# A change to a kernel

A Trainium2 kernel in Tile for eight cores. Each change is traced through the code before it is run; then its result is given, and at the end why.

## The inputs

From the reference program:

~~~python
D_MODEL = 1024
BATCH = 1
SEQ = 512
DEPTH = 2
N_A_LAYERS = DEPTH // 2
N_B_LAYERS = DEPTH - N_A_LAYERS
EPS = 1e-6
NEG_INF = -1e30
GDN_QK_HEADS = 8
GDN_V_HEADS = 16
GDN_HEAD_DIM = 128
GDN_QK_DIM = GDN_QK_HEADS * GDN_HEAD_DIM
GDN_V_DIM = GDN_V_HEADS * GDN_HEAD_DIM
GDN_CONV_DIM = 2 * GDN_QK_DIM + GDN_V_DIM
GDN_IN_DIM = GDN_CONV_DIM + GDN_V_DIM + 2 * GDN_V_HEADS
GDN_CONV_WIDTH = 4
GDN_CHUNK = 64
SWA_Q_HEADS = 16
SWA_KV_HEADS = 4
SWA_GROUP = SWA_Q_HEADS // SWA_KV_HEADS
SWA_HEAD_DIM = 64
SWA_WINDOW = 128
SWA_BLOCK = 128
REL_BUCKETS = 32
REL_MAX_DISTANCE = 128
D_FF = 2816
FFN_CONV_WIDTH = 3
kernel_name = 'hybrid_gdn_swa_yoco'
_drawn_inputs = setup_float32
def setup_float32(seed: int = 0) -> dict:
    key = jax.random.key(0)
    ks = jax.random.split(key, 24)
    f32 = jnp.float32
    def nrm(k, shape, scale):
        return jax.random.normal(k, shape, f32) * scale
    def gain(k, shape):
        return 1.0 + 0.02 * jax.random.normal(k, shape, f32)
    dt = jnp.exp(jax.random.uniform(ks[5], (N_A_LAYERS, GDN_V_HEADS), f32,
                                    minval=math.log(1e-3), maxval=math.log(1e-1)))
    return {
        'x': nrm(ks[0], (BATCH, SEQ, D_MODEL), 1.0),
        'a_norm_w': gain(ks[1], (N_A_LAYERS, D_MODEL)),
        'a_w_in': nrm(ks[2], (N_A_LAYERS, D_MODEL, GDN_IN_DIM), D_MODEL ** -0.5),
        'a_conv_w': nrm(ks[3], (N_A_LAYERS, GDN_CONV_WIDTH, GDN_CONV_DIM), GDN_CONV_WIDTH ** -0.5),
        'a_a_log': jnp.log(jax.random.uniform(ks[4], (N_A_LAYERS, GDN_V_HEADS), f32,
                                              minval=1.0, maxval=16.0)),
        'a_dt_bias': dt + jnp.log(-jnp.expm1(-dt)),
        'a_out_norm_w': gain(ks[6], (N_A_LAYERS, GDN_HEAD_DIM)),
        'a_w_out': nrm(ks[7], (N_A_LAYERS, GDN_V_DIM, D_MODEL), GDN_V_DIM ** -0.5),
        'kv_norm_w': gain(ks[8], (D_MODEL,)),
        'w_kv': nrm(ks[9], (D_MODEL, 2 * SWA_KV_HEADS * SWA_HEAD_DIM), D_MODEL ** -0.5),
        'b_norm_w': gain(ks[10], (N_B_LAYERS, D_MODEL)),
        'b_w_q': nrm(ks[11], (N_B_LAYERS, D_MODEL, SWA_Q_HEADS * SWA_HEAD_DIM), D_MODEL ** -0.5),
        'b_sinks': nrm(ks[12], (N_B_LAYERS, SWA_Q_HEADS), 0.5),
        'b_w_o': nrm(ks[13], (N_B_LAYERS, SWA_Q_HEADS * SWA_HEAD_DIM, D_MODEL),
                     (SWA_Q_HEADS * SWA_HEAD_DIM) ** -0.5),
        'rel_bias_table': nrm(ks[14], (REL_BUCKETS, SWA_Q_HEADS), 0.5),
        'ffn_norm_w': gain(ks[15], (DEPTH, D_MODEL)),
        'ffn_w_up': nrm(ks[16], (DEPTH, D_MODEL, 2 * D_FF), D_MODEL ** -0.5),
        'ffn_conv_w': nrm(ks[17], (DEPTH, FFN_CONV_WIDTH, 2 * D_FF), FFN_CONV_WIDTH ** -0.5),
        'ffn_conv_b': nrm(ks[18], (DEPTH, 2 * D_FF), 0.02),
        'ffn_w_down': nrm(ks[19], (DEPTH, D_FF, D_MODEL), D_FF ** -0.5),
        'final_norm_w': gain(ks[20], (D_MODEL,)),
    }
def setup_float32(seed=0):
    import zlib
    import numpy as np
    out = dict(_drawn_inputs(seed))
    spreads = {}
    factors = {'a_out_norm_w': 4.357,
     'kv_norm_w': 8.0,
     'b_norm_w': 8.0,
     'b_sinks': 64.0,
     'ffn_norm_w': 2.879,
     'ffn_conv_b': 3.022,
     'final_norm_w': 8.722}
    for name, (base, spread) in spreads.items():
        noise = np.random.default_rng([zlib.crc32(name.encode()), seed]).standard_normal(out[name].shape)
        drawn = base * np.exp(spread * noise) if base else spread * noise
        out[name] = jnp.asarray(drawn.astype(out[name].dtype))
    for name, factor in factors.items():
        out[name] = (out[name] * factor).astype(out[name].dtype)
    return out
def setup_inputs():
    return {k: jnp.asarray(v).astype(jnp.bfloat16) for k, v in setup_float32(0).items()}
~~~

## The kernel

This version passes the check below. Parts that the changes do not touch are left out, as marked.

~~~python
import math
from contextlib import ExitStack
import ml_dtypes
import numpy as np
import concourse.bass as bass
from concourse import mybir
F32 = mybir.dt.float32
BF = mybir.dt.bfloat16
HF = mybir.dt.float16
ALU = mybir.AluOpType
ACTF = mybir.ActivationFunctionType
AX = mybir.AxisListType
_SH = ("core_a", "core_b", "hbm")
NB = 4
P = 128
EPS = 1e-6
def input_shard_spec():
    return {
        "a_a_log": (None, _SH),
        "a_dt_bias": (None, _SH),
        "a_w_out": (None, None, _SH),
        "b_w_q": (None, None, _SH),
# ... lines 23 to 43 left out
def _masks():
# ... lines 45 to 47 left out
    for lv in range(7):
# ... lines 49 to 56 left out
            sel[base + c, c] = 1.0
    eye = np.eye(128, dtype=np.float32)
    return np.concatenate([eye] + ms, axis=1), np.concatenate([eye, neg_incl, neg_strict, sel], axis=1)
LOG=[]
class _Ev:
    def __init__(self):
        self.t = None
        self.waiters = []
class _Flow:
    LAT = {"PE": 0.22, "DVE": 0.12, "ACT": 0.15, "POOL": 0.15, None: 0.0}
    ENG = ("PE", "DVE", "ACT", "POOL")
    def __init__(self, hints=None):
        self.free = {e: 0.0 for e in self.ENG}
        self.dma = 1.4
        self.table = None
        self.dry = hints is None
        self.hints = hints or {}
        self.notes = {}
        self.q = {e: [] for e in self.ENG + (None,)}
        self.n = self.live = 0
        self.cur = None
    def op(self, e, dur):
        c = self.cur
        if c is None:
            return
        self.notes.setdefault((c["id"], c["k"]), e)
        start = max(self.free[e], c["t"] + (self.LAT[c["e"]] if c["e"] != e else 0.0))
        self.free[e] = c["t"] = start + dur
        c["e"] = e
    def now(self):
        return self.cur["t"] + self.LAT[self.cur["e"]] if self.cur else 0.0
    def transfer(self, lead, dur, tail):
        self.dma = max(self.dma, self.now() + lead) + dur
        return self.dma + tail
    def spawn(self, gen, name, t=None, prio=None):
        if prio is None:
            prio = self.cur["p"] if self.cur else 0.0
        self.live += 1
        c = {"t": self.now() if t is None else t, "e": None, "g": gen, "p": prio, "id": name, "k": 0}
        self.push(c)
    def push(self, c):
        self.n += 1
        c["n"] = self.n
        e = self.hints.get((c["id"], c["k"]))
        self.q[e].append((c["t"] + (self.LAT[c["e"]] if c["e"] != e else 0.0), c))
    def set(self, ev, delay=0.0):
        self.at(ev, self.now() + delay)
    def at(self, ev, t):
        ev.t = t
        for c in ev.waiters:
            if ev.t > c["t"]:
                c["t"], c["e"] = ev.t, None
            self.push(c)
        ev.waiters = []
# ... lines 111 to 125 left out
    def run(self):
        while True:
# ... lines 128 to 137 left out
            if isinstance(y, _Ev):
                if y.t is None:
                    y.waiters.append(c)
                    continue
                if y.t > c["t"]:
                    c["t"], c["e"] = y.t, None
            self.push(c)
        self.cur = None
def _fsz(ap):
    n = 1
    for d in ap.shape[1:]:
        n *= d
    return n
class _Eng:
    def __init__(self, eng, name):
        self._e, self._n, self._f = eng, name, None
    def __getattr__(self, a):
        fn = getattr(self._e, a)
        f, name = self._f, self._n
        def call(*args, **kw):
# ... lines 158 to 164 left out
                    d *= 4
            elif name == "ACT":
                d = 0.06 + n / 1200.0
                tb = {ACTF.Silu: "s", ACTF.Exp: "e", ACTF.Ln: "e"}.get(kw.get("func"), f.table)
                if tb != f.table:
                    f.table = tb
                    d += 1.28
            elif name == "POOL":
                d = 0.5 if kw.get("op") == ALU.pow else 0.1 + n / 420.0
            else:
                srcs = [x for x in list(args) + list(kw.values()) if hasattr(x, "dtype") and hasattr(x, "shape") and x is not o and _fsz(x) > 1]
                fast = o.dtype != F32 and all(x.dtype != F32 and x.space != bass.MemoryType.PSUM for x in srcs)
# ... lines 177 to 181 left out
                d = 0.065 + n / rate
            f.op(name, d)
            if not f.dry or f.cur is None:
                import sys as _s
                r = fn(*args, **kw)
                fr = _s._getframe(1)
                if fr.f_code.co_name in ("mm","pw","zmask"): fr=fr.f_back
                LOG.append((r, name, fr.f_lineno, fr.f_code.co_name, fr.f_locals.get("b"), fr.f_locals.get("l"), fr.f_locals.get("s"), fr.f_locals.get("lv"), f.free[name]-d, d))
                return r
        return call
def kernel(tc, ins, outs):
    nc = tc.nc
    V, S, G, T = _Eng(nc.vector, "DVE"), _Eng(nc.scalar, "ACT"), _Eng(nc.gpsimd, "POOL"), _Eng(nc.tensor, "PE")
    SY = nc.sync
    out = outs[0]
    GROUPS = [list(range(8))]
# ... lines 198 to 203 left out
    rvec_d = nc.dram_tensor("rvec", [2, 384], F32)
    es = ExitStack()
    with es:
# ... lines 207 to 209 left out
        def ctile(shape, dt, name, pool=None):
            return (pool or cp).tile(shape, dt, name=name)
        banks = [pp.tile([P, 512], F32, name=f"bank{i}") for i in range(8)]
        stock = {"bank": banks}
        pools = {}
        ev = {}
        F = None
        def E(*k):
            return ev.setdefault(k, _Ev())
        def acquire(kind):
            p = pools[kind]
            while not p["free"]:
                ev = _Ev()
                p["wait"].append(ev)
                yield ev
            p["free"].sort()
            t, i = p["free"].pop(0)
            if t > F.cur["t"]:
                F.cur["t"], F.cur["e"] = t, None
            return kind, i, p["items"][i]
        def release(tok):
            kind, i, _ = tok
            p = pools[kind]
            p["free"].append((F.now(), i))
            if p["wait"]:
                F.set(p["wait"].pop(0))
        def bview(tok, shape, dt=F32):
            ap = tok[2][:]
            if dt != F32:
                ap = ap.bitcast(dt)
            n = 1
            for d in shape[1:]:
                n *= d
            ap = ap[0:shape[0], 0:n]
            if len(shape) == 3:
                ap = ap.rearrange("p (a b) -> p a b", a=shape[1])
            elif len(shape) == 4:
                ap = ap.rearrange("p (a b c) -> p a b c", a=shape[1], b=shape[2])
            return ap
        def workspace(kind, count, spec, alias=()):
            stock[kind] = []
            for k in range(count):
                d = {n: cp.tile(sh, dt, name=f"{kind}{k}_{n}") for n, (sh, dt) in spec.items()}
                for a, b_ in alias:
                    d[a] = d[b_]
                stock[kind].append(d)
        eo = [ctile([P, 8, 256], HF, f"eo{b}") for b in range(NB)]
        eh = [ctile([P, 8, P], HF, f"eh_{b}") for b in range(NB)]
        er = [ctile([8, P], F32, f"er_{b}") for b in range(NB)]
        ea = [ctile([P, 8, 384], HF, f"ea{b}") for b in range(NB)]
        eat = [eo[b][:, :, 0:P] for b in range(NB)]
        ef = [eo[b][:].bitcast(BF)[:, :, 0:130] for b in range(NB)]
        wout = ctile([P, 16, P], BF, "wout")
        wup = [ctile([P, 8, 736], BF, f"wup{l}") for l in range(2)]
        wdn = [ctile([P, 8, 3, P], BF, f"wdn{l}") for l in range(2)]
        win = ctile([P, 8, 772], BF, "win")
        winf = win[:].rearrange("p a b -> p (a b)")
# ... lines 267 to 289 left out
        dec = {}
# ... lines 291 to 296 left out
        crow = ctile([8, 2, 384], BF, "crow")
        arow = ctile([4, 512], BF, "arow")
        colt = ctile([P, 32], F32, "colt")
        ccol = ctile([P, 6, 8], F32, "ccol")
        acol = ctile([P, 4, 4], F32, "acol")
        h = ctile([P, 512], F32, "h")
        Sst = ctile([P, 2, P], F32, "Sst")
        Sbf = ctile([P, 2, P], HF, "Sbf")
# ... lines 305 to 318 left out
        wfb = ctile([P, P], BF, "wfb")
        bias = ctile([P, 2, 256], F32, "bias")
# ... lines 321 to 328 left out
        ident = c16t[:, 0:128]
        masks = c16t[:, 128:128 + 896].rearrange("p (l i) -> p l i", l=7)
        identf = cf[:, 0:128]
        utri_s = cf[:, 128:256]
        H2 = ([P, 2, P], HF)
        workspace("A", 4, {
            "sz": H2, "qkv": ([P, 4, P], HF), "qd": H2, "ktok": ([P, P], HF), "vb": H2,
            "AT": H2, "Z": H2, "Z0": H2, "Z1": H2, "TU0": ([P, 2, 2, P], HF), "TU1": ([P, 2, 2, P], HF), "X": H2,
            "sn": ([P, 2], F32), "nr2": ([P, 1], F32), "znr": ([P, 2], F32), "rn": ([P, 2], F32), "brn": ([P, 2], F32), "kdr": ([P, 2], F32),
            "qe": ([P, 1], F32), "so": ([P, 2], F32), "sn2": ([P, 2], F32), "rn2": ([P, 2], F32),
        }, alias=(("vn", "Z0"), ("vs", "Z1"), ("t1", "X")))
        workspace("U", 3, {"sg": ([P, 3, P], HF), "ma": ([P, 3 * P], HF)})
        workspace("F", 2, {
            "qT": ([P, P], HF), "s": ([P, 2, 256], F32), "pr": ([P, 2, 256], HF), "pT": ([P, 2, 2, P], HF), "mt": ([P, P], HF),
            "mx": ([P, 2], F32), "nm": ([P, 2], F32), "ds": ([P, 2], F32), "sm": ([P, 2], F32), "es": ([P, 2], F32), "den": ([P, 2], F32),
        })
        workspace("H", 3, {"mh": ([P, P], HF), "sq": ([P, P], BF), "rr": ([1, P], F32), "ms": ([P, 1], F32)})
        workspace("I", 2, {"mf": ([P, 130], BF), "jk": ([P, P], BF), "ss": ([P, 1], F32)})
        workspace("J", 2, {"tot": ([P, 1], F32), "ms": ([P, 1], F32), "rs": ([P, 1], F32)})
        for d in stock["A"]:
            f1 = d["TU1"][:].rearrange("p a b c -> p (a b c)")
            d["sq"] = f1[:, 0:256].bitcast(BF).rearrange("p (a b) -> p a b", a=2)
            d["mo"] = f1[:, 256:512]
        stock["xn"] = [xnb, h[:].bitcast(HF)]
        pid_sp = SY.partition_id()
        kv_off = SY.snap((pid_sp // 2) * 64)
# ... lines 355 to 357 left out
        def dyn(base, mul, n):
            return bass.ds(pid_sp * mul + base, n)
        def ld(o, i, *k, slow=False, q=None):
            n = _fsz(o) * o.shape[0] * (4 if o.dtype == F32 else 2)
            t = F.transfer(1.0, n / 340e3 * (2 if slow else 1) + 0.01, 1.1)
            if not F.dry:
                (q or SY).dma_start(out=o, in_=i)
            for kk in k:
                F.at(E(*kk), t)
        def mm(o, l, r, start=True, stop=True):
            n = _fsz(o)
            if start and n >= 64 and F.cur and F.cur["t"] > 3.0:
                gap = F.cur["t"] + F.LAT[F.cur["e"]] - F.free["PE"] if F.cur["e"] != "PE" else 0.0
                if gap > 0.9 and not F.dry:
                    for _ in range(int((gap - 0.3) * 0.7 / (n / 1950.0))):
                        nc.tensor.matmul(o, warm[:, 0:o.shape[0]], warm[:, 0:n], start=True, stop=True)
            return T.matmul(o, l, r, start=start, stop=stop)
        def colv(i):
            return colt[:, i:i + 1]
        def cw(l, g, t, j):
            return ccol[:, g * 3 + t, l * 3 + j:l * 3 + j + 1]
        def cb_(l, g, t):
            return ccol[:, g * 3 + t, 6 + l:7 + l]
        def pw(o, i):
            return G.tensor_tensor(out=o, in0=i, in1=mhalf[:, 0:o.shape[-1]], op=ALU.pow)
        def send(dst, src, done, parts=False):
            F.op("POOL", 0.1)
            t = F.transfer(0.5, _fsz(src) * 2 * src.shape[0] * 8 / 360e3, 1.3)
            if not F.dry:
                sem = cc.sems[sem_i[0]]
                sem_i[0] += 1
                pat = "R p f -> S (R p) f" if parts else "R p f -> S p R f"
                inc = cc.remote_dma_broadcast_einops(dst, src, remote_sem=sem, repeat=pat)
                cc.wait_inc(sem, inc, acquire=[dst])
            F.at(done, t)
        wv = ins["a_w_in"][0].rearrange("(kt p) c -> p kt c", p=P)
        def loads():
            PQ = nc.gpsimd
# ... lines 396 to 427 left out
        def load_ffn(l):
            wu = ins["ffn_w_up"][l].rearrange("(kt p) c -> p kt c", p=P)
            G.memset(wup[l][:, :, 704:736], 0.0)
            for k in range(0, 8, 2):
                for c in (0, 352):
                    ld(wup[l][:, k:k + 2, c:c + 352], wu[:, k:k + 2, dyn(c * 8, 352, 352)], ("wup", l))
            if l == 0:
                load_dn(0)
        def load_dn(l):
            wd = ins["ffn_w_down"][l].rearrange("(r c) f -> c r f", c=352)
            for r in range(0, 8, 4):
                ld(wdn[l][:, r:r + 4, 0, :], wd[0:128, r:r + 4], slow=True)
                ld(wdn[l][:, r:r + 4, 1, :], wd[128:256, r:r + 4], slow=True)
                ld(wdn[l][0:96, r:r + 4, 2, :], wd[256:352, r:r + 4], ("wdn", l), slow=True)
        def startup():
# ... lines 443 to 447 left out
            V.memset(ones_f[:], 1.0)
            if not F.dry:
                nc.scalar.preload_act_table_set("natural_log_exp_and_others")
            F.table = "e"
            F.op("ACT", 1.28)
            V.memset(conv_in[:, :, 0:3], 0.0)
            G.memset(tab[:], 1.0)
# ... lines 455 to 462 left out
        def gains():
            yield E("rows")
            bk = yield from acquire("bank")
            pr = bview(bk, [P, 32], BF)
            T.transpose(pr[:, 0:19], rows[0:19, :], identb[0:19, 0:19])
            V.tensor_copy(colt[:, 0:19], pr[:, 0:19])
            release(bk)
            F.set(E("cols"))
        def convw():
            yield E("cbf")
            yield E("arow")
            bk = yield from acquire("bank")
            pr = bview(bk, [P, 4, 4], BF)
            for m in range(4):
                T.transpose(pr[:, m, :], arow[:, m * P:(m + 1) * P], identb[0:4, 0:4])
            V.tensor_copy(acol[:], pr)
            release(bk)
            yield
            for m in range(4):
                for j in range(4):
                    V.tensor_scalar(out=diagA[:, m * 4 + j, :], in0=ident, scalar1=acol[:, m, j:j + 1], scalar2=None, op0=ALU.mult)
                yield
            F.set(E("diagA"))
# ... lines 486 to 509 left out
        def decay():
# ... lines 511 to 528 left out
            S.activation(out=ez[:], in_=az[:], func=ACTF.Exp)
            S.activation(out=ea_[:], in_=abias[:, 2:4], func=ACTF.Exp)
            S.activation(out=lz[:], in_=ez[:], func=ACTF.Ln, bias=ones_f[:, 0:1])
            yield
            V.scalar_tensor_tensor(out=sp[:], in0=zf, scalar=0.0, in1=lz[:], op0=ALU.max, op1=ALU.add)
            V.scalar_tensor_tensor(out=g[:].rearrange("p (b h) -> p b h", h=2), in0=sp[:, 8:16].rearrange("p (b h) -> p b h", h=2), scalar=-1.0,
                                   in1=ea_[:].unsqueeze(1).broadcast_to([P, NB, 2]), op0=ALU.mult, op1=ALU.mult)
# ... lines 536 to 547 left out
            yield E("cbf")
            for b in range(NB):
                F.spawn(decay_block(b), ("decay_block", b), prio=-1.0 + 0.1 * b)
            for b in range(NB):
                yield E("dec", b)
                yield E("egr", b)
            yield E("dcol")
            if not F.dry:
                nc.scalar.preload_act_table(ACTF.Silu)
            F.op("ACT", 1.28)
            F.table = "s"
            F.set(E("silu"))
        def decay_block(b):
            g, ngc = dec["g"], dec["ngc"]
            bk = yield from acquire("bank")
            pe = bview(bk, [P, 2, P])
            for hh in range(2):
                mm(pe[:, hh, :], g[:, 2 * b + hh:2 * b + hh + 1].broadcast_to([P, P]), utri_s, True, False)
                mm(pe[:, hh, :], identb, neg_incl, False, True)
            yield
            for hh in range(2):
                S.activation(out=Em[:, 2 * b + hh, :], in_=pe[:, hh, :], func=ACTF.Exp, bias=ngc[:, 2 * b + hh:2 * b + hh + 1])
            release(bk)
            F.set(E("dec", b))
            yield
            if b % 2 == 0:
                bk = yield from acquire("bank")
                pg = bview(bk, [P, 4, P])
                for q in range(4):
                    mm(pg[:, q, :], g[:, 2 * b + q:2 * b + q + 1].broadcast_to([P, P]), utri_s)
                yield
                S.activation(out=egrow[:, 2 * b:2 * b + 4, :], in_=pg, func=ACTF.Exp)
                release(bk)
                F.set(E("egr", b))
                F.set(E("egr", b + 1))
        def decay_cols():
            gc, kd0, egc = dec["gc"], dec["kd0"], dec["egc"]
            yield
            S.activation(out=beta[:], in_=dec["sp"][:, 0:8], func=ACTF.Exp, scale=-1.0)
            S.activation(out=egc[:], in_=gc[:, 0, :], func=ACTF.Exp)
            S.activation(out=egl[:], in_=gc[:, 1, :], func=ACTF.Exp)
            S.activation(out=kdec[:], in_=kd0[:], func=ACTF.Exp)
            V.tensor_scalar(out=negb[:], in0=egc[:], scalar1=-1.0, scalar2=None, op0=ALU.mult)
            F.set(E("dcol"))
        def resid():
            yield E("xs")
            yield E("cbf")
            bk = yield from acquire("bank")
            pxs = bview(bk, [P, NB, P], BF)
            for b in range(NB):
                T.transpose(pxs[:, b, :], xs[:, b, :], identb)
            yield
            V.tensor_copy(h[:], pxs.rearrange("p a b -> p (a b)"))
            release(bk)
            F.set(E("resid"))
        def ffncols():
            yield E("crow")
            bk = yield from acquire("bank")
            pr = bview(bk, [P, 6, 8], BF)
            for g in range(2):
                for t in range(3):
                    T.transpose(pr[:, g * 3 + t, :], crow[:, g, t * P:(t + 1) * P], identb[0:8, 0:8])
            V.tensor_copy(ccol[:], pr)
            release(bk)
            F.set(E("ccol"))
            yield
            yield from make_diag(0)
        def make_diag(l):
            for g in range(2):
                for t in range(3):
                    for j in range(3):
                        G.tensor_scalar(out=diagF[l][:, (g * 3 + t) * 3 + j, :], in0=ident, scalar1=cw(l, g, t, j), scalar2=1.0, op0=ALU.mult, op1=ALU.mult)
                        yield
            F.set(E("diagF", l))
# ... lines 622 to 644 left out
        def late_up():
            for b in range(NB):
                yield E("x", b)
            yield E("resid")
            load_ffn(1)
        def late_dn():
            yield E("bias")
            load_dn(1)
# ... lines 653 to 673 left out
        def zproj(b, w):
            yield E("win", 512)
            bk = yield from acquire("bank")
            pz = bview(bk, [P, 2 * P])
            for kt in range(8):
                mm(pz, xT[:, kt, b * P:(b + 1) * P], win[:, kt, 512:768], kt == 0, kt == 7)
            yield E("silu")
            S.activation(out=w["sz"][:].rearrange("p a b -> p (a b)"), in_=pz, func=ACTF.Silu)
            release(bk)
            F.set(E("z", b))
        def stA(b, w):
            blk = slice(b * P, (b + 1) * P)
# ... lines 686 to 702 left out
            for m in range(4):
                for j in range(4):
                    mm(p2[:, m, :], diagA[:, m * 4 + j, :], conv_in[:, m, b * P + j:b * P + j + P], j == 0, j == 3)
            yield E("silu")
            qkv = w["qkv"]
            S.activation(out=qkv[:], in_=p2, func=ACTF.Silu)
            release(bk)
            yield
            F.spawn(l2n(b, w), ("l2n", b))
# ... lines 712 to 716 left out
            Z = w["Z"]
            for hh in range(2):
                V.scalar_tensor_tensor(out=Z[:, hh, :], in0=pkq[:, 1, :], scalar=w["znr"][:, hh:hh + 1], in1=Em[:, 2 * b + hh, :], op0=ALU.mult, op1=ALU.mult)
            def zmask(lv):
                zl = w["Z%d" % (lv % 2)]
                (V if lv < 2 else G).tensor_tensor(out=zl[:], in0=Z[:], in1=masks[:, lv:lv + 1, :].broadcast_to([P, 2, P]), op=ALU.mult)
                return zl
# ... lines 724 to 726 left out
            V.scalar_tensor_tensor(out=w["AT"][:], in0=pkq[:, 0:1, :].broadcast_to([P, 2, P]), scalar=w["rn"][:, 0:1], in1=Em[:, 2 * b:2 * b + 2, :], op0=ALU.mult, op1=ALU.mult)
            release(bk)
            yield
            TU = None
            for lv in range(7):
                last = lv == 6
                TUn = w["TU%d" % (lv % 2)]
                if lv == 0:
# ... lines 735 to 742 left out
                    release(bk)
                    zl = zmask(1)
                else:
                    bk = yield from acquire("bank")
                    px = bview(bk, [P, 2, P])
                    for hh in range(2):
                        mm(px[:, hh, :], zl[:, hh, :], TU[:, hh, 0, :])
                    yield
                    X = w["X"]
                    S.copy(X[:], px)
                    release(bk)
                    if not last:
                        F.spawn(zm_side(zmask, lv + 1, b), ("zm", b, lv))
                    yield
                    bk = yield from acquire("bank")
                    pty = bview(bk, [P, 2, 2, P])
                    cols = slice(1, 2) if last else slice(0, 2)
                    if not last:
                        mm(pty[:, 0, 0, :], TU[:, 0, 1, :], X[:, 0, :])
                    mm(pty[:, 0, 1, :], X[:, 0, :], TU[:, 0, 1, :])
                    if not last:
                        mm(pty[:, 1, 0, :], ident, TU[:, 1, 0, :], True, False)
                        mm(pty[:, 1, 0, :], TU[:, 1, 1, :], X[:, 1, :], False, True)
                    mm(pty[:, 1, 1, :], ident, TU[:, 1, 1, :], True, False)
                    mm(pty[:, 1, 1, :], X[:, 1, :], TU[:, 1, 1, :], False, True)
                    yield
                    V.tensor_tensor(out=TUn[:, 0, cols, :], in0=pty[:, 0, cols, :], in1=TU[:, 0, cols, :], op=ALU.add)
                    S.copy(TUn[:, 1, cols, :], pty[:, 1, cols, :])
                    release(bk)
                    if not last:
                        yield E("zm", b, lv + 1)
                        zl = w["Z%d" % ((lv + 1) % 2)]
                TU = TUn
                yield
# ... lines 777 to 779 left out
            yield E("z", b)
        def zm_side(zmask, lv, b):
            zmask(lv)
            F.set(E("zm", b, lv))
            yield
        def l2n(b, w):
            qkv = w["qkv"]
            yield E("dcol")
            V.tensor_tensor(out=w["sq"][:], in0=qkv[:, 0:2, :], in1=qkv[:, 0:2, :], op=ALU.mult)
            yield
            bk = yield from acquire("bank")
            pn = bview(bk, [P, 2])
            for c in range(2):
                mm(pn[:, c:c + 1], w["sq"][:, 1 - c, :], ones_bf[:])
            yield
            sn = w["sn"]
            V.tensor_scalar(out=w["nr2"][:], in0=pn[:, 0:1], scalar1=-1.0, scalar2=-EPS, op0=ALU.mult, op1=ALU.add)
            V.reciprocal(out=w["nr2"][:], in_=w["nr2"][:])
            V.tensor_scalar(out=w["znr"][:], in0=beta[:, 2 * b:2 * b + 2], scalar1=w["nr2"][:], scalar2=None, op0=ALU.mult)
            F.set(E("nr2", b))
            V.tensor_scalar(out=sn[:], in0=pn[:, 0:1].broadcast_to([P, 2]), scalar1=EPS, scalar2=None, op0=ALU.add)
            V.tensor_scalar(out=w["qe"][:], in0=pn[:, 1:2], scalar1=128.0 * 128.0 * EPS, scalar2=128.0 * 128.0 * EPS * EPS, op0=ALU.mult, op1=ALU.add)
            release(bk)
            yield
            G.tensor_tensor(out=w["rn"][:], in0=sn[:], in1=pmh[:], op=ALU.pow)
            F.set(E("rk", b))
            F.spawn(ktok_v(b, w), ("ktok", b), prio=10.0 + b)
            yield
# ... lines 808 to 817 left out
            V.tensor_copy(w["ktok"][:], pt[:, 0, :])
# ... lines 819 to 821 left out
            V.tensor_tensor(out=w["qd"][:], in0=egrow[:, 2 * b:2 * b + 2, :], in1=w["qkv"][:, 0:1, :].broadcast_to([P, 2, P]), op=ALU.mult)
            F.set(E("kv", b))
        def stB(b, w):
            U = w["U"]
# ... lines 826 to 833 left out
                    V.scalar_tensor_tensor(out=r[:, hh, :], in0=pks[:, hh, :], scalar=negb[:, 2 * b + hh:2 * b + hh + 1], in1=w["vb"][:, hh, :], op0=ALU.mult, op1=ALU.add)
# ... lines 835 to 875 left out
            V.tensor_tensor(out=t1[:], in0=po, in1=w["sz"][:], op=ALU.mult)
# ... lines 877 to 890 left out
            V.tensor_scalar(out=w["mo"][:].rearrange("p (a b) -> p a b", a=2), in0=pt, scalar1=colv(16), scalar2=None, op0=ALU.mult)
            release(bk)
            send(eo[b][:], w["mo"][:], E("eo", b))
        def post_h(s, b, bk, gain):
            blk = slice(b * P, (b + 1) * P)
            w = yield from acquire("H")
            V.tensor_tensor(out=h[:, blk], in0=bview(bk, [P, P]), in1=h[:, blk], op=ALU.add)
            release(bk)
            if gain is None:
                V.tensor_copy(w[2]["mh"][:], h[:, blk])
            else:
                V.tensor_scalar(out=w[2]["mh"][:], in0=h[:, blk], scalar1=gain, scalar2=None, op0=ALU.mult)
            F.spawn(stats(s, b, w), ("stats", s, b), prio=0.0)
            send(eh[b][:], w[2]["mh"][:], E("eh", s, b))
# ... lines 905 to 935 left out
        def stC(b):
            yield E("resid")
            yield E("wout")
            bk = yield from acquire("bank")
            pc = bview(bk, [P, P])
            for kt in range(16):
                mm(pc, wout[:, kt, :], eo[b][:, kt // 2, (kt % 2) * P:(kt % 2 + 1) * P], kt == 0, kt == 15)
                if kt == 7:
                    yield
            yield
            yield from post_h(0, b, bk, colv(17))
# ... lines 947 to 966 left out
        def upconv(l, g, b, w):
            if b > 0:
                yield E("u", l, g, b - 1)
            yield
            sg, ma = w[2]["sg"], w[2]["ma"]
            if g == 1:
                yield E("uc", l, 0, b)
            bk = yield from acquire("bank")
            pcv = bview(bk, [P, 3, P])
            for t in range(3):
                for j in range(3):
                    mm(pcv[:, t, :], diagF[l][:, (g * 3 + t) * 3 + j, :], ubuf[l][:, 3 * g + t, b * P + j:b * P + j + P], j == 0, j == 2)
            yield
            if g == 0:
                for t in range(3):
                    S.activation(out=sg[:, t, :], in_=pcv[:, t, :], func=ACTF.Silu, bias=cb_(l, 0, t))
                release(bk)
                F.set(E("uc", l, 0, b))
            else:
                for t in range(3):
                    V.scalar_tensor_tensor(out=ma[:, t * P:(t + 1) * P], in0=pcv[:, t, :], scalar=cb_(l, 1, t), in1=sg[:, t, :], op0=ALU.add, op1=ALU.mult)
                release(bk)
                send(ea[b][:], ma[:], E("ea", l, b))
                release(w)
                F.set(E("uc", l, 1, b))
        def down_tiles(b):
            n = 0
            for r in range(8):
                for t in range(3):
                    K = 96 if t == 2 else 128
                    yield n, r, t, K
                    n += 1
        def stE(b):
            yield E("wdn", 0)
            bk = yield from acquire("bank")
            pc = bview(bk, [P, P])
            for n, r, t, K in down_tiles(b):
                mm(pc, wdn[0][0:K, r, t, :], ea[b][0:K, r, t * P:(t + 1) * P], n == 0, n == 23)
                if n in (7, 15):
                    yield
            yield
            yield from post_h(1, b, bk, None)
        def stF(b):
            blk = slice(b * P, (b + 1) * P)
            yield E("watt")
            yield E("bias")
            wqh, wkvh = wq.bitcast(HF), wkv.bitcast(HF)
            w_ = yield from acquire("F")
            w = w_[2]
            e = eh[b]
            b1 = yield from acquire("bank")
# ... lines 1018 to 1030 left out
            V.tensor_tensor(out=w["qT"][:], in0=pqk[:, 0, :], in1=rbt[b][:], op=ALU.mult)
# ... lines 1032 to 1087 left out
        def stG(b):
            bk = yield from acquire("bank")
            pc = bview(bk, [P, P])
            for kt in range(8):
                mm(pc, wo[:, kt, :], eat[b][:, kt, :], kt == 0, kt == 7)
            yield
            yield from post_h(2, b, bk, colv(18))
        def stI(b):
# ... lines 1096 to 1105 left out
                    yield
            yield
            mf = w["mf"]
            S.activation(out=w["jk"][:], in_=pc, func=ACTF.Square, accum_out=w["ss"][:])
            V.tensor_tensor(out=mf[:, 0:P], in0=pc, in1=wfb[:], op=ALU.mult)
            release(bk)
            V.tensor_copy(mf[:, P:P + 1], w["ss"][:])
            V.tensor_tensor(out=mf[:, P + 1:P + 2], in0=w["ss"][:], in1=mf[:, P:P + 1], op=ALU.subtract)
            send(ef[b], mf[:], E("ef", b))
            release(w_)
        def stJ(b):
            w_ = yield from acquire("J")
            w = w_[2]
            wf = yield from acquire("F")
            ot = wf[2]["s"][:].rearrange("p a b -> p (a b)").bitcast(BF).rearrange("p (r c) -> p r c", r=8)
            V.reduce_sum(out=w["tot"][:], in_=ef[b][:, :, P:P + 2], axis=AX.XY)
            V.tensor_scalar(out=w["ms"][:], in0=w["tot"][:], scalar1=1.0 / 1024, scalar2=EPS, op0=ALU.mult, op1=ALU.add)
            yield
            pw(w["rs"][:], w["ms"][:])
            yield
            V.tensor_scalar(out=ot, in0=ef[b][:, :, 0:P], scalar1=w["rs"][:], scalar2=None, op0=ALU.mult)
            ld(out[0, b * P:(b + 1) * P, :], ot.rearrange("p r c -> p (r c)"))
            release(wf)
            release(w_)
        PR = {"A": lambda b: 0.0, "B": lambda b: 0.0, "C": lambda b: 0.0, "U0": lambda b: 1.0 + 0.1 * b, "E": lambda b: 0.5 + 0.1 * b,
              "F": lambda b: 0.0, "G": lambda b: 0.0, "U1": lambda b: 1.0 + 0.1 * b, "I": lambda b: 0.0, "J": lambda b: 0.0}
        def rank(p):
            F.cur["p"] = p
        def block(b):
            w = yield from acquire("A")
            rank(PR["A"](b))
            yield from stA(b, w[2])
            rank(PR["B"](b))
            yield from stB(b, w[2])
            release(w)
            yield E("eo", b)
            rank(PR["C"](b))
            yield from stC(b)
            yield E("eh", 0, b)
            rank(PR["U0"](b))
            yield from up(0, 0, b)
            yield E("ea", 0, b)
            rank(PR["E"](b))
            yield from stE(b)
            yield E("eh", 1, b)
            rank(PR["F"](b))
            yield from stF(b)
            yield E("eat", b)
            rank(PR["G"](b))
            yield from stG(b)
            yield E("eh", 2, b)
            rank(PR["U1"](b))
            yield from up(1, 2, b)
            yield E("ea", 1, b)
            rank(PR["I"](b))
            yield from stI(b)
            yield E("ef", b)
            rank(PR["J"](b))
            yield from stJ(b)
        hints = None
        for dry in (True, True, False):
            F = _Flow(hints)
# ... lines 1168 to 1170 left out
            pools.clear()
            pools.update({k: {"free": [(0.0, i) for i in range(len(v))], "items": v, "wait": []} for k, v in stock.items()})
            ev.clear()
            F.spawn(startup(), "startup", 0.0, 0.0)
# ... lines 1175 to 1192 left out
~~~

## The check

Each version is built for the chip and then run in the instruction-level simulator with its race detector on. The run must end, and the outputs must be finite and agree with the reference within bounds. A version can fail by a data race, a semaphore race, a deadlock, NaN or inf, wrong values, a read of memory that it has not written, or a refusal by the build. The simulator fills memory that was never written with NaN and refuses most reads of bytes that still belong to an earlier tile. Tile gives a tile its slot at its first write; tiles of one tag take their slots in the order in which the code first writes them, while other ready work may be reordered; a deadlock over slots is found when the kernel is built.

## Change 1, to the kernel above

~~~diff
--- before.py
+++ after.py
@@ -57,7 +57,6 @@
             sel[base + c, c] = 1.0
     eye = np.eye(128, dtype=np.float32)
     return np.concatenate([eye] + ms, axis=1), np.concatenate([eye, neg_incl, neg_strict, sel], axis=1)
-LOG=[]
 class _Ev:
     def __init__(self):
         self.t = None
@@ -68,7 +67,6 @@
     def __init__(self, hints=None):
         self.free = {e: 0.0 for e in self.ENG}
         self.dma = 1.4
-        self.table = None
         self.dry = hints is None
         self.hints = hints or {}
         self.notes = {}
@@ -165,10 +163,6 @@
                     d *= 4
             elif name == "ACT":
                 d = 0.06 + n / 1200.0
-                tb = {ACTF.Silu: "s", ACTF.Exp: "e", ACTF.Ln: "e"}.get(kw.get("func"), f.table)
-                if tb != f.table:
-                    f.table = tb
-                    d += 1.28
             elif name == "POOL":
                 d = 0.5 if kw.get("op") == ALU.pow else 0.1 + n / 420.0
             else:
@@ -182,12 +176,7 @@
                 d = 0.065 + n / rate
             f.op(name, d)
             if not f.dry or f.cur is None:
-                import sys as _s
-                r = fn(*args, **kw)
-                fr = _s._getframe(1)
-                if fr.f_code.co_name in ("mm","pw","zmask"): fr=fr.f_back
-                LOG.append((r, name, fr.f_lineno, fr.f_code.co_name, fr.f_locals.get("b"), fr.f_locals.get("l"), fr.f_locals.get("s"), fr.f_locals.get("lv"), f.free[name]-d, d))
-                return r
+                return fn(*args, **kw)
         return call
 def kernel(tc, ins, outs):
     nc = tc.nc
@@ -258,7 +247,7 @@
         er = [ctile([8, P], F32, f"er_{b}") for b in range(NB)]
         ea = [ctile([P, 8, 384], HF, f"ea{b}") for b in range(NB)]
         eat = [eo[b][:, :, 0:P] for b in range(NB)]
-        ef = [eo[b][:].bitcast(BF)[:, :, 0:130] for b in range(NB)]
+        ef = [eo[b][:].bitcast(F32)[:, :, 0:65] for b in range(NB)]
         wout = ctile([P, 16, P], BF, "wout")
         wup = [ctile([P, 8, 736], BF, f"wup{l}") for l in range(2)]
         wdn = [ctile([P, 8, 3, P], BF, f"wdn{l}") for l in range(2)]
@@ -298,6 +287,7 @@
         arow = ctile([4, 512], BF, "arow")
         colt = ctile([P, 32], F32, "colt")
         ccol = ctile([P, 6, 8], F32, "ccol")
+        hcb = ctile([P, 3, 2], F32, "hcb")
         acol = ctile([P, 4, 4], F32, "acol")
         h = ctile([P, 512], F32, "h")
         Sst = ctile([P, 2, P], F32, "Sst")
@@ -332,23 +322,34 @@
         utri_s = cf[:, 128:256]
         H2 = ([P, 2, P], HF)
         workspace("A", 4, {
-            "sz": H2, "qkv": ([P, 4, P], HF), "qd": H2, "ktok": ([P, P], HF), "vb": H2,
-            "AT": H2, "Z": H2, "Z0": H2, "Z1": H2, "TU0": ([P, 2, 2, P], HF), "TU1": ([P, 2, 2, P], HF), "X": H2,
+            "big": ([P, 2048], HF), "sz": H2, "qkv": ([P, 4, P], HF), "qd": H2, "ktok": ([P, P], HF), "vb": H2, "AT": H2,
             "sn": ([P, 2], F32), "nr2": ([P, 1], F32), "znr": ([P, 2], F32), "rn": ([P, 2], F32), "brn": ([P, 2], F32), "kdr": ([P, 2], F32),
             "qe": ([P, 1], F32), "so": ([P, 2], F32), "sn2": ([P, 2], F32), "rn2": ([P, 2], F32),
-        }, alias=(("vn", "Z0"), ("vs", "Z1"), ("t1", "X")))
-        workspace("U", 3, {"sg": ([P, 3, P], HF), "ma": ([P, 3 * P], HF)})
-        workspace("F", 2, {
-            "qT": ([P, P], HF), "s": ([P, 2, 256], F32), "pr": ([P, 2, 256], HF), "pT": ([P, 2, 2, P], HF), "mt": ([P, P], HF),
             "mx": ([P, 2], F32), "nm": ([P, 2], F32), "ds": ([P, 2], F32), "sm": ([P, 2], F32), "es": ([P, 2], F32), "den": ([P, 2], F32),
         })
+        for d in stock["A"]:
+            big = d["big"][:]
+            def part(lo, n, *dims, ap=None):
+                v = big[:, lo:lo + n]
+                if len(dims) == 2:
+                    v = v.rearrange("p (a b) -> p a b", a=dims[0])
+                elif len(dims) == 3:
+                    v = v.rearrange("p (a b c) -> p a b c", a=dims[0], b=dims[1])
+                return v
+            d["TU0"], d["TU1"] = part(0, 512, 2, 2, P), part(512, 512, 2, 2, P)
+            for n, k in (("Z", 0), ("Z0", 1), ("Z1", 2), ("X", 3)):
+                d[n] = part(1024 + 256 * k, 256, 2, P)
+            d["vn"], d["vs"], d["t1"] = d["Z0"], d["Z1"], d["X"]
+            d["sq"] = big[:, 0:256].bitcast(BF).rearrange("p (a b) -> p a b", a=2)
+            d["mo"] = big[:, 256:512]
+            d["s"] = big[:, 0:1024].bitcast(F32).rearrange("p (a b) -> p a b", a=2)
+            d["ot"] = big[:, 0:1024].bitcast(BF).rearrange("p (r c) -> p r c", r=8)
+            d["pr"], d["pT"] = part(1024, 512, 2, 256), part(1536, 512, 2, 2, P)
+            d["qT"], d["mt"] = d["ktok"], d["AT"][:, 0, :]
+        workspace("U", 3, {"sg": ([P, 3, P], HF), "ma": ([P, 3 * P], HF)})
         workspace("H", 3, {"mh": ([P, P], HF), "sq": ([P, P], BF), "rr": ([1, P], F32), "ms": ([P, 1], F32)})
-        workspace("I", 2, {"mf": ([P, 130], BF), "jk": ([P, P], BF), "ss": ([P, 1], F32)})
+        workspace("I", 2, {"mf": ([P, 65], F32), "jk": ([P, P], BF)})
         workspace("J", 2, {"tot": ([P, 1], F32), "ms": ([P, 1], F32), "rs": ([P, 1], F32)})
-        for d in stock["A"]:
-            f1 = d["TU1"][:].rearrange("p a b c -> p (a b c)")
-            d["sq"] = f1[:, 0:256].bitcast(BF).rearrange("p (a b) -> p a b", a=2)
-            d["mo"] = f1[:, 256:512]
         stock["xn"] = [xnb, h[:].bitcast(HF)]
         pid_sp = SY.partition_id()
         kv_off = SY.snap((pid_sp // 2) * 64)
@@ -448,7 +449,6 @@
             V.memset(ones_f[:], 1.0)
             if not F.dry:
                 nc.scalar.preload_act_table_set("natural_log_exp_and_others")
-            F.table = "e"
             F.op("ACT", 1.28)
             V.memset(conv_in[:, :, 0:3], 0.0)
             G.memset(tab[:], 1.0)
@@ -466,6 +466,7 @@
             pr = bview(bk, [P, 32], BF)
             T.transpose(pr[:, 0:19], rows[0:19, :], identb[0:19, 0:19])
             V.tensor_copy(colt[:, 0:19], pr[:, 0:19])
+            V.tensor_scalar(out=colt[:, 16:17], in0=colt[:, 16:17], scalar1=0.5, scalar2=None, op0=ALU.mult)
             release(bk)
             F.set(E("cols"))
         def convw():
@@ -529,6 +530,10 @@
             S.activation(out=ez[:], in_=az[:], func=ACTF.Exp)
             S.activation(out=ea_[:], in_=abias[:, 2:4], func=ACTF.Exp)
             S.activation(out=lz[:], in_=ez[:], func=ACTF.Ln, bias=ones_f[:, 0:1])
+            if not F.dry:
+                nc.scalar.preload_act_table_set("exp_and_others")
+            F.op("ACT", 1.28)
+            F.set(E("tanh"))
             yield
             V.scalar_tensor_tensor(out=sp[:], in0=zf, scalar=0.0, in1=lz[:], op0=ALU.max, op1=ALU.add)
             V.scalar_tensor_tensor(out=g[:].rearrange("p (b h) -> p b h", h=2), in0=sp[:, 8:16].rearrange("p (b h) -> p b h", h=2), scalar=-1.0,
@@ -548,15 +553,6 @@
             yield E("cbf")
             for b in range(NB):
                 F.spawn(decay_block(b), ("decay_block", b), prio=-1.0 + 0.1 * b)
-            for b in range(NB):
-                yield E("dec", b)
-                yield E("egr", b)
-            yield E("dcol")
-            if not F.dry:
-                nc.scalar.preload_act_table(ACTF.Silu)
-            F.op("ACT", 1.28)
-            F.table = "s"
-            F.set(E("silu"))
         def decay_block(b):
             g, ngc = dec["g"], dec["ngc"]
             bk = yield from acquire("bank")
@@ -608,6 +604,7 @@
                 for t in range(3):
                     T.transpose(pr[:, g * 3 + t, :], crow[:, g, t * P:(t + 1) * P], identb[0:8, 0:8])
             V.tensor_copy(ccol[:], pr)
+            V.tensor_scalar(out=hcb[:], in0=ccol[:, 0:3, 6:8], scalar1=0.5, scalar2=None, op0=ALU.mult)
             release(bk)
             F.set(E("ccol"))
             yield
@@ -677,8 +674,11 @@
             pz = bview(bk, [P, 2 * P])
             for kt in range(8):
                 mm(pz, xT[:, kt, b * P:(b + 1) * P], win[:, kt, 512:768], kt == 0, kt == 7)
-            yield E("silu")
-            S.activation(out=w["sz"][:].rearrange("p a b -> p (a b)"), in_=pz, func=ACTF.Silu)
+            yield E("tanh")
+            szf = w["sz"][:].rearrange("p a b -> p (a b)")
+            S.activation(out=szf, in_=pz, func=ACTF.Tanh, scale=0.5)
+            yield
+            V.scalar_tensor_tensor(out=szf, in0=szf, scalar=1.0, in1=pz, op0=ALU.add, op1=ALU.mult)
             release(bk)
             F.set(E("z", b))
         def stA(b, w):
@@ -703,9 +703,11 @@
             for m in range(4):
                 for j in range(4):
                     mm(p2[:, m, :], diagA[:, m * 4 + j, :], conv_in[:, m, b * P + j:b * P + j + P], j == 0, j == 3)
-            yield E("silu")
+            yield E("tanh")
             qkv = w["qkv"]
-            S.activation(out=qkv[:], in_=p2, func=ACTF.Silu)
+            S.activation(out=qkv[:], in_=p2, func=ACTF.Tanh, scale=0.5)
+            yield
+            V.scalar_tensor_tensor(out=qkv[:], in0=qkv[:], scalar=1.0, in1=p2, op0=ALU.add, op1=ALU.mult)
             release(bk)
             yield
             F.spawn(l2n(b, w), ("l2n", b))
@@ -743,6 +745,24 @@
                     release(bk)
                     zl = zmask(1)
                 else:
+                    if last:
+                        bk = yield from acquire("bank")
+                        px = bview(bk, [P, 2, 64])
+                        for hh in range(2):
+                            mm(px[64:128, hh, :], Z[0:64, hh, 64:128], TU[0:64, hh, 0, 0:64])
+                        yield
+                        X = w["X"]
+                        S.copy(X[64:128, :, 0:64], px[64:128, :, :])
+                        release(bk)
+                        yield
+                        bk = yield from acquire("bank")
+                        pu = bview(bk, [P, 2, 64])
+                        for hh in range(2):
+                            mm(pu[0:64, hh, :], X[64:128, hh, 0:64], TU[64:128, hh, 1, 64:128])
+                        yield
+                        V.tensor_copy(TU[0:64, :, 1, 64:128], pu[0:64, :, :])
+                        release(bk)
+                        break
                     bk = yield from acquire("bank")
                     px = bview(bk, [P, 2, P])
                     for hh in range(2):
@@ -751,25 +771,23 @@
                     X = w["X"]
                     S.copy(X[:], px)
                     release(bk)
-                    if not last:
+                    if lv < 5:
                         F.spawn(zm_side(zmask, lv + 1, b), ("zm", b, lv))
                     yield
                     bk = yield from acquire("bank")
                     pty = bview(bk, [P, 2, 2, P])
-                    cols = slice(1, 2) if last else slice(0, 2)
-                    if not last:
-                        mm(pty[:, 0, 0, :], TU[:, 0, 1, :], X[:, 0, :])
-                    mm(pty[:, 0, 1, :], X[:, 0, :], TU[:, 0, 1, :])
-                    if not last:
-                        mm(pty[:, 1, 0, :], ident, TU[:, 1, 0, :], True, False)
-                        mm(pty[:, 1, 0, :], TU[:, 1, 1, :], X[:, 1, :], False, True)
-                    mm(pty[:, 1, 1, :], ident, TU[:, 1, 1, :], True, False)
-                    mm(pty[:, 1, 1, :], X[:, 1, :], TU[:, 1, 1, :], False, True)
+                    for hh in range(2):
+                        if hh == 1:
+                            mm(pty[:, hh, 0, :], ident, TU[:, hh, 0, :], True, False)
+                        mm(pty[:, hh, 0, :], TU[:, hh, 1, :], X[:, hh, :], hh == 0, True)
+                        if hh == 1:
+                            mm(pty[:, hh, 1, :], ident, TU[:, hh, 1, :], True, False)
+                        mm(pty[:, hh, 1, :], X[:, hh, :], TU[:, hh, 1, :], hh == 0, True)
                     yield
-                    V.tensor_tensor(out=TUn[:, 0, cols, :], in0=pty[:, 0, cols, :], in1=TU[:, 0, cols, :], op=ALU.add)
-                    S.copy(TUn[:, 1, cols, :], pty[:, 1, cols, :])
+                    V.tensor_tensor(out=TUn[:, 0, :, :], in0=pty[:, 0, :, :], in1=TU[:, 0, :, :], op=ALU.add)
+                    S.copy(TUn[:, 1, :, :], pty[:, 1, :, :])
                     release(bk)
-                    if not last:
+                    if lv < 5:
                         yield E("zm", b, lv + 1)
                         zl = w["Z%d" % ((lv + 1) % 2)]
                 TU = TUn
@@ -793,12 +811,13 @@
                 mm(pn[:, c:c + 1], w["sq"][:, 1 - c, :], ones_bf[:])
             yield
             sn = w["sn"]
-            V.tensor_scalar(out=w["nr2"][:], in0=pn[:, 0:1], scalar1=-1.0, scalar2=-EPS, op0=ALU.mult, op1=ALU.add)
+            V.tensor_scalar(out=w["nr2"][:], in0=pn[:, 0:1], scalar1=-1.0, scalar2=-4.0 * EPS, op0=ALU.mult, op1=ALU.add)
             V.reciprocal(out=w["nr2"][:], in_=w["nr2"][:])
             V.tensor_scalar(out=w["znr"][:], in0=beta[:, 2 * b:2 * b + 2], scalar1=w["nr2"][:], scalar2=None, op0=ALU.mult)
             F.set(E("nr2", b))
-            V.tensor_scalar(out=sn[:], in0=pn[:, 0:1].broadcast_to([P, 2]), scalar1=EPS, scalar2=None, op0=ALU.add)
-            V.tensor_scalar(out=w["qe"][:], in0=pn[:, 1:2], scalar1=128.0 * 128.0 * EPS, scalar2=128.0 * 128.0 * EPS * EPS, op0=ALU.mult, op1=ALU.add)
+            V.tensor_scalar(out=sn[:, 0:1], in0=pn[:, 0:1], scalar1=4.0 * EPS, scalar2=None, op0=ALU.add)
+            V.tensor_scalar(out=sn[:, 1:2], in0=pn[:, 0:1], scalar1=0.25, scalar2=EPS, op0=ALU.mult, op1=ALU.add)
+            V.tensor_scalar(out=w["qe"][:], in0=pn[:, 1:2], scalar1=128.0 * 128.0 * EPS, scalar2=128.0 * 128.0 * EPS * 4.0 * EPS, op0=ALU.mult, op1=ALU.add)
             release(bk)
             yield
             G.tensor_tensor(out=w["rn"][:], in0=sn[:], in1=pmh[:], op=ALU.pow)
@@ -969,8 +988,6 @@
                 yield E("u", l, g, b - 1)
             yield
             sg, ma = w[2]["sg"], w[2]["ma"]
-            if g == 1:
-                yield E("uc", l, 0, b)
             bk = yield from acquire("bank")
             pcv = bview(bk, [P, 3, P])
             for t in range(3):
@@ -979,10 +996,15 @@
             yield
             if g == 0:
                 for t in range(3):
-                    S.activation(out=sg[:, t, :], in_=pcv[:, t, :], func=ACTF.Silu, bias=cb_(l, 0, t))
+                    S.activation(out=sg[:, t, :], in_=pcv[:, t, :], func=ACTF.Tanh, scale=0.5, bias=hcb[:, t, l:l + 1])
+                yield
+                V.tensor_scalar(out=sg[:], in0=sg[:], scalar1=0.5, scalar2=0.5, op0=ALU.mult, op1=ALU.add)
+                for t in range(3):
+                    V.scalar_tensor_tensor(out=sg[:, t, :], in0=pcv[:, t, :], scalar=cb_(l, 0, t), in1=sg[:, t, :], op0=ALU.add, op1=ALU.mult)
                 release(bk)
                 F.set(E("uc", l, 0, b))
             else:
+                yield E("uc", l, 0, b)
                 for t in range(3):
                     V.scalar_tensor_tensor(out=ma[:, t * P:(t + 1) * P], in0=pcv[:, t, :], scalar=cb_(l, 1, t), in1=sg[:, t, :], op0=ALU.add, op1=ALU.mult)
                 release(bk)
@@ -1011,7 +1033,7 @@
             yield E("watt")
             yield E("bias")
             wqh, wkvh = wq.bitcast(HF), wkv.bitcast(HF)
-            w_ = yield from acquire("F")
+            w_ = yield from acquire("A")
             w = w_[2]
             e = eh[b]
             b1 = yield from acquire("bank")
@@ -1106,29 +1128,27 @@
                     yield
             yield
             mf = w["mf"]
-            S.activation(out=w["jk"][:], in_=pc, func=ACTF.Square, accum_out=w["ss"][:])
-            V.tensor_tensor(out=mf[:, 0:P], in0=pc, in1=wfb[:], op=ALU.mult)
-            release(bk)
-            V.tensor_copy(mf[:, P:P + 1], w["ss"][:])
-            V.tensor_tensor(out=mf[:, P + 1:P + 2], in0=w["ss"][:], in1=mf[:, P:P + 1], op=ALU.subtract)
+            S.activation(out=w["jk"][:], in_=pc, func=ACTF.Square, accum_out=mf[:, 64:65])
+            V.tensor_tensor(out=mf[:, 0:64].bitcast(BF), in0=pc, in1=wfb[:], op=ALU.mult)
+            release(bk)
             send(ef[b], mf[:], E("ef", b))
             release(w_)
         def stJ(b):
             w_ = yield from acquire("J")
             w = w_[2]
-            wf = yield from acquire("F")
-            ot = wf[2]["s"][:].rearrange("p a b -> p (a b)").bitcast(BF).rearrange("p (r c) -> p r c", r=8)
-            V.reduce_sum(out=w["tot"][:], in_=ef[b][:, :, P:P + 2], axis=AX.XY)
+            wf = yield from acquire("A")
+            ot = wf[2]["ot"]
+            V.reduce_sum(out=w["tot"][:], in_=ef[b][:, :, 64:65], axis=AX.XY)
             V.tensor_scalar(out=w["ms"][:], in0=w["tot"][:], scalar1=1.0 / 1024, scalar2=EPS, op0=ALU.mult, op1=ALU.add)
             yield
             pw(w["rs"][:], w["ms"][:])
             yield
-            V.tensor_scalar(out=ot, in0=ef[b][:, :, 0:P], scalar1=w["rs"][:], scalar2=None, op0=ALU.mult)
+            V.tensor_scalar(out=ot, in0=ef[b][:, :, 0:64].bitcast(BF), scalar1=w["rs"][:], scalar2=None, op0=ALU.mult)
             ld(out[0, b * P:(b + 1) * P, :], ot.rearrange("p r c -> p (r c)"))
             release(wf)
             release(w_)
-        PR = {"A": lambda b: 0.0, "B": lambda b: 0.0, "C": lambda b: 0.0, "U0": lambda b: 1.0 + 0.1 * b, "E": lambda b: 0.5 + 0.1 * b,
-              "F": lambda b: 0.0, "G": lambda b: 0.0, "U1": lambda b: 1.0 + 0.1 * b, "I": lambda b: 0.0, "J": lambda b: 0.0}
+        PR = {"A": lambda b: 0.0, "B": lambda b: 0.0, "C": lambda b: 0.0, "U0": lambda b: 0.0, "E": lambda b: 0.0,
+              "F": lambda b: 0.0, "G": lambda b: 0.0, "U1": lambda b: 0.0, "I": lambda b: 0.0, "J": lambda b: 0.0}
         def rank(p):
             F.cur["p"] = p
         def block(b):
~~~

### Trace

1. Hunks in order.
 - `LOG` and the table-cost model are removed.
 - `ef` becomes an F32 view of `eo`.
 - New `hcb` [P,3,2].
 - The A workspace gets `big` [P,2048] HF with views. Kind F is removed, and `stF` and `stJ` take A.
 - `mf` becomes [P,65] F32.
 - `colt` column 16 is halved.
 - A table preload sets `E("tanh")`. The waits on `dec`, `egr`, `dcol` and the `silu` event go.
 - `zproj`, `stA` and `upconv` use Tanh.
 - Level 6 of the inverse is done on 64-blocks.
 - `l2n` constants change.
 - The g==1 wait moves after the matmuls.
 - `stI`/`stJ` use the packed `mf`, and PR is flattened.

2. Is `f.table` or `LOG` read elsewhere? Every printed use is deleted together. Part of `call` is left out, but the printed ACT branch was the only user of the table. Closed on printed lines.

3. Gate scale. `sz` = (tanh(z/2)+1)·z = 2·silu(z). It multiplies `po` in `t1`, and `mo` is later scaled by `colv(16)`, which `gains` halves before `E("cols")`. Factor 2·0.5 = 1. The `scalar_tensor_tensor` has one PSUM input (`pz`) and works in place elementwise on `szf`. The bank is released after it. Closed.

4. q, k, v are now 2·silu. `pn` is four times as large.
 - `nr2` = -1/(4n+4eps), and k·k is 4x, so Z is unchanged.
 - `rn` is `sn` to the power `pmh`. If `pmh` were -0.5 in both columns, the two differing columns of `sn` would be suspect.
 - The recurrence decides. `r` = -e^gc·(k·S) + `vb` with k unnormalized needs vb = v·sqrt(n), which fits a (-1/2, +1/2) pair in `pmh`.
 - Then column 0 = (4n+4eps)^-1/2, half the old value, and column 1 = sqrt(0.25·4n+eps), the old value.
 - `pks` is 2x and `vb` is 2v·sqrt(n), so `r` is 2x. A factor from column 0 restores u.
 - `AT` = 4x·(1/2) = 2x, and `qd` is 2x, so `po` is 2x.
 - `qe` = 128²·EPS·(4n+4eps) is 4x, matching po².
 The definition of `pmh` and the full `ktok_v` are left out, but the constants agree only with that reading.

5. FFN gate. Tanh(0.5·x + hcb), with `hcb[:, t, l]` = 0.5·`ccol[:, t, 6+l]`, is the same index as `cb_(l,0,t)`. Then 0.5·t+0.5 is the sigmoid, times (x+b). `hcb` is written in `ffncols` before `make_diag(0)`, and `upconv` multiplies by `diagF`. The `upconv` tail reads `sg` only after `yield E("uc", l, 0, b)`, in the same workspace. Closed.

6. The moved wait: g==1 now holds a bank while it waits for g==0. Can banks run out? U has three items, so at most three g==1 streams hold one, and five of eight remain for g==0. Other printed holders release without needing the g==1 bank. How many banks `stF` holds together is left out. F had two items and A has four, so more `stF` may overlap. Not closed entirely, but each block reaches `stF` after its own `eh` exchange, which staggers them.

7. A views.
 - TU0 0:512, TU1 512:1024, Z 1024:1280, Z0 1280:1536, Z1 1536:1792, X 1792:2048; none overlap.
 - `sq` 0:256 and `mo` 256:512 now lie in TU0, formerly TU1. Which TU survives? Level 5 writes `TU1`, then `TU = TUn`; level 6 updates `TU` in place and breaks. The survivor is TU1, so `sq` and `mo` are free in `stB`. Lines that set `w["U"]` are left out; the loop carries `TU`.
 - The early `sq` in `l2n` is read by `pn` before `nr2`, which precedes Z and then TU0.
 - `s` is 0:1024 HF = 512 F32 = [2,256], `pr` 1024:1536, `pT` 1536:2048. `ot` has 1024 BF = [8,128], and `s` is done with by then.

8. A reuse: `mo` may still be read by a send when `stF` writes `s`. The send is traced as a reader of `w["mo"]`, and Tile tracks write-after-read by tile history. `release(w)` after `stB` orders the program text. Four A items serve four blocks, and `stB` gives its item back before `stF` asks, so nobody holds one A while asking for another. `stJ` holds J only. Space: `big` has 4096 bytes, equal to the TU, Z and X tiles it replaces, and the F pool vanishes, so the total falls.

9. Level 6. Z has partition j and column i, and level 6 joins rows 0:64 to columns 64:128.
 - The old px = zl^T·T is nonzero only in rows 64:128 and columns 0:64, because T is block diagonal with 64-blocks after level 5. The new px uses Z[0:64,64:128] and T[0:64,0:64]: same.
 - The old U gained X^T·U, nonzero at [0:64, 64:128]. The new `pu` uses X[64:128,0:64] and U[64:128,64:128]: same. The overwritten block was zero, so a copy equals an add.
 - Unmasked Z is safe: the block has no diagonal.
 - Only U is used afterwards, as the old `cols = slice(1, 2)` shows.

10. Legality. lhsT and rhs start at 0 with output at 64, then at 64 with output at 0. The Trainium skill takes the row tile from the operand start and the column tile from the output start, at multiples of 32. Two row tiles in one bank at once? `px` and `pu` come from separate acquires, and the copy that empties the bank lies between. Warm matmuls use all rows, overlapping the real row tile, so they are no disjoint tile. `hh` 0 and 1 share a row tile and use separate columns, each a single start/stop group. Closed.

11. Levels 1 to 5: for hh=0 one matmul with start and stop; for hh=1 identity start then X accumulates. Groups follow one another in the bank, so no open group has its bits cleared. `zm_side` is spawned for lv<5 and waited for lv<5: paired.

12. Removed block. `silu` implied that `dec`, `egr` and `dcol` were done. Now who orders `Em` before Z? `l2n` keeps `yield E("dcol")`, though the old `silu` made that redundant, so that wait is written explicitly. The lines of `stA` before Z and of `ktok_v` before `qd` are left out; a missing wait on `dec` or `egr` could be a read of unwritten memory, but no printed line shows it. A remaining wait on `silu` is likewise not printed. The `exp_and_others` set holds both exp and tanh by the Trainium skill.

13. `ef`: bytes 0:260 of each 512-byte slot as before. `accum_out=mf[:, 64:65]` is F32, and `mf[:, 0:64].bitcast(BF)` is [P,128]. `stJ` sums [P,8,1] over XY to [P,1] and reads 64 F32 as 128 BF; the inner run is contiguous and the outer step is a whole number of elements in either type. Every byte comes from the exchange. Closed.

14. Weighing. No printed line fails. The riskiest new access is the 64-block write `V.tensor_copy(TU[0:64, :, 1, 64:128], ...)`, closed by the `break` that leaves TU1 as survivor. Residual risk is the unseen waits on `dec` and `egr` and the bank count in `stF`. A pass is expected.

Verdict before the run: it passes the check (chance of passing: 77 in 100).

### Result

The version passed the check.

## Why change 1 passed

A near version produced NaN or inf:

~~~text
concourse.bass_interp.WorkerFailure: Worker process crashed during simulation: 1 (exit code 1), 4 (exit code 1), 7 (exit code 1)
Worker 1 raised bass_rust.NonfiniteError: I0_mf_313 has 1 nan elements, 0.006009615384615385%
(The other workers' errors are in this exception's `raised`, and on stderr.)
~~~

From that version to this one:

~~~diff
--- before.py
+++ after.py
@@ -248,5 +248,5 @@
         ea = [ctile([P, 8, 384], HF, f"ea{b}") for b in range(NB)]
         eat = [eo[b][:, :, 0:P] for b in range(NB)]
-        ef = [eo[b][:].bitcast(BF)[:, :, 0:130] for b in range(NB)]
+        ef = [eo[b][:].bitcast(F32)[:, :, 0:65] for b in range(NB)]
         wout = ctile([P, 16, P], BF, "wout")
         wup = [ctile([P, 8, 736], BF, f"wup{l}") for l in range(2)]
@@ -349,5 +349,5 @@
         workspace("U", 3, {"sg": ([P, 3, P], HF), "ma": ([P, 3 * P], HF)})
         workspace("H", 3, {"mh": ([P, P], HF), "sq": ([P, P], BF), "rr": ([1, P], F32), "ms": ([P, 1], F32)})
-        workspace("I", 2, {"mf": ([P, 130], BF), "jk": ([P, P], BF)})
+        workspace("I", 2, {"mf": ([P, 65], F32), "jk": ([P, P], BF)})
         workspace("J", 2, {"tot": ([P, 1], F32), "ms": ([P, 1], F32), "rs": ([P, 1], F32)})
         stock["xn"] = [xnb, h[:].bitcast(HF)]
@@ -1129,6 +1129,6 @@
             yield
             mf = w["mf"]
-            S.activation(out=w["jk"][:], in_=pc, func=ACTF.Square, accum_out=mf[:, P:P + 2].bitcast(F32))
-            V.tensor_tensor(out=mf[:, 0:P], in0=pc, in1=wfb[:], op=ALU.mult)
+            S.activation(out=w["jk"][:], in_=pc, func=ACTF.Square, accum_out=mf[:, 64:65])
+            V.tensor_tensor(out=mf[:, 0:64].bitcast(BF), in0=pc, in1=wfb[:], op=ALU.mult)
             release(bk)
             send(ef[b], mf[:], E("ef", b))
@@ -1139,10 +1139,10 @@
             wf = yield from acquire("A")
             ot = wf[2]["ot"]
-            V.reduce_sum(out=w["tot"][:], in_=ef[b][:, :, P:P + 2].bitcast(F32), axis=AX.XY)
+            V.reduce_sum(out=w["tot"][:], in_=ef[b][:, :, 64:65], axis=AX.XY)
             V.tensor_scalar(out=w["ms"][:], in0=w["tot"][:], scalar1=1.0 / 1024, scalar2=EPS, op0=ALU.mult, op1=ALU.add)
             yield
             pw(w["rs"][:], w["ms"][:])
             yield
-            V.tensor_scalar(out=ot, in0=ef[b][:, :, 0:P], scalar1=w["rs"][:], scalar2=None, op0=ALU.mult)
+            V.tensor_scalar(out=ot, in0=ef[b][:, :, 0:64].bitcast(BF), scalar1=w["rs"][:], scalar2=None, op0=ALU.mult)
             ld(out[0, b * P:(b + 1) * P, :], ot.rearrange("p r c -> p (r c)"))
             release(wf)
~~~

The riskiest place is the squared-sum slot in `mf`, which must carry a float32 sum beside 128 bfloat16 values through one send. In the passing version `workspace("I", ...)` declares `mf` as `([P, 65], F32)`, the sum goes to `accum_out=mf[:, 64:65]` in its own type, and only the wholly bfloat16 part is bitcast, `mf[:, 0:64].bitcast(BF)`. Nobody reads the sum's bytes as bfloat16.

The near version kept `mf` as `([P, 130], BF)` and wrote the sum through `mf[:, P:P + 2].bitcast(F32)`. The send then read `mf[:]` as bfloat16, so the sum's low 16 bits counted as a number of their own. When they hold all ones in the exponent field and a nonzero mantissa, that reading is NaN.

The message fits: `I0_mf_313 has 1 nan elements`, and 0.006009615384615385% is 1 in 16640, which is 128 × 130, the tile's bfloat16 elements. The message does not name the instruction, but the send is the only printed access that takes all 16640 elements of `mf` at once. It fits a NaN in bytes that were written as a float32 sum: in the simulator, the values that this send reads must be finite in the type in which it reads them. The same bytes as float32 are finite, and the run passed.

On a chip. No chip run of this version is shown, and a pass in the simulator leaves that open.

The trace in hindsight. The forecast was right. Step 13 covered the place where the near version failed: "`accum_out=mf[:, 64:65]` is F32". It closed type, shape and coverage but did not say why the tile is float32 here, that a sum's low half read as bfloat16 can be NaN.

Step 12 is right that "The `exp_and_others` set holds both exp and tanh by the Trainium skill"; the page lists both. Step 7 counts agree: 2048 elements, no overlap.

Step 4 guessed `pmh`, and steps 6, 7 and 12 rested on left-out lines of `stF`, `stB`, `stA` and `ktok_v`; the pass settles these doubts for the simulator: `pmh` values, the bank count, and that `Em` and `egrow` were written before they were read.

To carry over. When a change packs a float32 value into a 16-bit tile by bitcast, check in which type each later reader, a send included, takes those bytes: the low half can be NaN as bfloat16.
